# Two-layer encoder mixing attention, gated recurrence and window pooling, two sequences

A Trainium2 kernel in Tile, and a series of changes to it. Each change is traced through the code, then its result is given.

The loop over `n` handles two layers of two sequences. For each one, `hprep_gen` normalises and transposes the input into split F32R tiles `H`, and TensorE projects keys, values and queries through PSUM banks. Then `run` interleaves two generators by a weighted clock: `attn_gen` does scores, softmax, fp16 splitting, DMA transposes and the value product, while `side_gen` does recurrence, pooling, gates and the second query group. Predicates on `QF`, `QT` and `SG` hold `attn_gen` until what it reads has been emitted. Most tiles come from the shared-tag pools `sp`, `hp`, `sm`, `psS` and `psB`; the framework places the semaphores from recorded reads and writes, and `wout_gen` adds the residual.

## The inputs

The reference program's inputs, by name, type and shape:

~~~text
x_prompt: float32 [1, 1024, 1024]
x_sample: float32 [1, 1024, 1024]
c_prompt: float32 [1, 1024]
c_sample: float32 [1, 1024]
ada_w: float32 [2, 1024, 3072]
ada_b: float32 [2, 3072]
norm_pre: float32 [2, 1024]
norm_post: float32 [2, 1024]
w_in: float32 [2, 1024, 2304]
w_out: float32 [2, 1024, 1024]
pool_w: float32 [2, 4, 64, 64]
pool_scale: float32 [2, 256]
q_norm: float32 [2, 64]
k_norm: float32 [2, 64]
conv_w: float32 [2, 4, 256]
conv_b: float32 [2, 256]
rg_wa: float32 [2, 2, 4, 64, 64]
rg_ba: float32 [2, 2, 256]
rg_wx: float32 [2, 2, 4, 64, 64]
rg_bx: float32 [2, 2, 256]
rg_lambda: float32 [2, 2, 256]
~~~

## The kernel

This version passes the check below.

~~~python
from contextlib import ExitStack
import concourse.bass as bass
import concourse.tile as tile
from concourse import mybir
from concourse._compat import with_exitstack
from concourse.masks import make_identity
F32 = mybir.dt.float32
F32R = mybir.dt.float32r
F16 = mybir.dt.float16
I32 = mybir.dt.int32
AF = mybir.ActivationFunctionType
ALU = mybir.AluOpType
AX = mybir.AxisListType
P = 128
D = 1024
T = 1024
NK = D // P
HD = 64
EPS = 1e-6
DEPTH = 2
C_POOL, C_Q, C_K, C_V, C_RG, C_GATE = 0, 256, 768, 896, 1024, 1280
PSHIFT = 9.704060527839234
R_ADAB, R_NPRE, R_NPOST, R_PSC, R_CW, R_CB, R_BA, R_BX, R_LAM = 0, 24, 32, 40, 42, 50, 52, 56, 60
@with_exitstack
def tile_hymba_encoder(
    ctx: ExitStack,
    tc: tile.TileContext,
    x_prompt: bass.AP,
    x_sample: bass.AP,
    c_prompt: bass.AP,
    c_sample: bass.AP,
    ada_w: bass.AP,
    ada_b: bass.AP,
    norm_pre: bass.AP,
    norm_post: bass.AP,
    w_in: bass.AP,
    w_out: bass.AP,
    pool_w: bass.AP,
    pool_scale: bass.AP,
    q_norm: bass.AP,
    k_norm: bass.AP,
    conv_w: bass.AP,
    conv_b: bass.AP,
    rg_wa: bass.AP,
    rg_ba: bass.AP,
    rg_wx: bass.AP,
    rg_bx: bass.AP,
    rg_lambda: bass.AP,
    rope_cos: bass.AP,
    rope_sin: bass.AP,
    edge_rcnt: bass.AP,
    y_prompt: bass.AP,
    y_sample: bass.AP,
    nsl: int = 2 * DEPTH,
):
    nc = tc.nc
    ctx.enter_context(tc.manual_schedule())
    cp = ctx.enter_context(tc.tile_pool(name="cp", bufs=1))
    sp = ctx.enter_context(tc.tile_pool(name="sp", bufs=47))
    hp_ = ctx.enter_context(tc.tile_pool(name="hp", bufs=4))
    sm = ctx.enter_context(tc.tile_pool(name="sm", bufs=12))
    psS = ctx.enter_context(tc.tile_pool(name="psS", bufs=2, space=bass.MemoryType.PSUM))
    psB = ctx.enter_context(tc.tile_pool(name="psB", bufs=4, space=bass.MemoryType.PSUM))
    dr = ctx.enter_context(tc.tile_pool(name="dr", bufs=1, space=bass.MemoryType.DRAM))
    uid = [0]
    def nm(s):
        uid[0] += 1
        return f"{s}_{uid[0]}"
    def slot(shape, dt, name):
        return sp.tile(shape, dt, tag="s", name=nm(name))
    def half(shape, dt, name):
        return hp_.tile(shape, dt, tag="h", name=nm(name))
    def small(n, name, dt=F32):
        return sm.tile([P, n], dt, tag="m", name=nm(name))
    def bank(name):
        return psB.tile([P, 512], F32, tag="b", name=nm(name))
    def act(out, in_, func, **kw):
        nc.scalar.activation(out=out, in_=in_, func=func, **kw)
    def run(*streams):
        live = [[0.0, w, g, None] for w, g in streams]
        while live:
            ready = [z for z in live if z[3] is None or z[3]()]
            z = min(ready, key=lambda z: z[0] / z[1])
            z[3] = None
            try:
                c = next(z[2])
            except StopIteration:
                live.remove(z)
                continue
            if callable(c):
                z[3] = c
            else:
                z[0] += c
    def drain(g):
        run((1.0, g))
    ident = cp.tile([P, P], F32, name="ident")
    make_identity(nc, ident)
    identr = cp.tile([P, P], F32R, name="identr")
    nc.vector.tensor_copy(identr, ident)
    ones1 = cp.tile([1, P], F32, name="ones1")
    nc.vector.memset(ones1, 1.0)
    neghalf = cp.tile([P, 8], F32, name="neghalf")
    nc.vector.memset(neghalf, -0.5)
    edge = cp.tile([P, 2, 2, 8], F32, name="edge")
    junk = cp.tile([P, 1024], mybir.dt.bfloat16, name="junk")
    x_in = [x_prompt[0], x_sample[0]]
    x_out = [y_prompt[0], y_sample[0]]
    x_mid = [dr.tile([T, D], F32, name=nm("xmid")) for _ in range(2)]
    rscr = dr.tile([2, 2, T], F32, name="rscr")
    gscr = dr.tile([2, D], F32, name="gscr")
    def x_src(n):
        return x_in[n % 2] if n < 2 else x_mid[n % 2]
    def x_dst(n):
        return x_mid[n % 2] if n < nsl - 2 else x_out[n % 2]
    PT = {}
    G = {}
    def load_rows(l):
        pr = half([64, P], F32, "prow")
        for r0, n, src in (
            (R_ADAB, 24, ada_b[l].rearrange("(r c) -> r c", c=P)),
            (R_NPRE, 8, norm_pre[l].rearrange("(r c) -> r c", c=P)),
            (R_NPOST, 8, norm_post[l].rearrange("(r c) -> r c", c=P)),
            (R_PSC, 2, pool_scale[l].rearrange("(r c) -> r c", c=P)),
            (R_CW, 8, conv_w[l].rearrange("j (r c) -> (j r) c", c=P)),
            (R_CB, 2, conv_b[l].rearrange("(r c) -> r c", c=P)),
            (R_BA, 4, rg_ba[l].rearrange("z (r c) -> (z r) c", c=P)),
            (R_BX, 4, rg_bx[l].rearrange("z (r c) -> (z r) c", c=P)),
            (R_LAM, 4, rg_lambda[l].rearrange("z (r c) -> (z r) c", c=P)),
        ):
            nc.sync.dma_start(out=pr[r0:r0 + n, :], in_=src)
        ps = bank("prT")
        nc.tensor.transpose(ps[:, :64], pr, ident[:64, :64])
        pt = cp.tile([P, 64], F32, name=f"pt{l}")
        nc.vector.tensor_copy(pt, ps[:, :64])
        PT[l] = pt
    def rg_params(l):
        pt = PT[l]
        lam = pt[:, R_LAM:R_LAM + 4]
        z = small(4, "z")
        nc.vector.tensor_scalar(out=z, in0=lam, scalar1=-1.0, scalar2=0.0, op0=ALU.mult, op1=ALU.max)
        az = small(4, "az")
        act(az, lam, AF.Abs)
        w = small(4, "w")
        act(w, az, AF.Exp, scale=-1.0)
        d = small(4, "d")
        nc.vector.tensor_scalar(out=d, in0=w, scalar1=2.0, scalar2=None, op0=ALU.add)
        nc.vector.reciprocal(out=d, in_=d)
        s = small(4, "s")
        nc.vector.tensor_tensor(out=s, in0=w, in1=d, op=ALU.mult)
        s2 = small(4, "s2")
        nc.vector.tensor_tensor(out=s2, in0=s, in1=s, op=ALU.mult)
        acc = small(4, "acc")
        nc.vector.memset(acc, 1.0 / 19)
        for k in (17, 15, 13, 11, 9, 7, 5, 3, 1):
            nc.vector.tensor_tensor(out=acc, in0=acc, in1=s2, op=ALU.mult)
            nc.vector.tensor_scalar(out=acc, in0=acc, scalar1=1.0 / k, scalar2=None, op0=ALU.add)
        nc.vector.tensor_tensor(out=acc, in0=acc, in1=s, op=ALU.mult)
        sft = small(4, "sft")
        nc.vector.scalar_tensor_tensor(out=sft, in0=acc, scalar=2.0, in1=z, op0=ALU.mult, op1=ALU.add)
        rp = cp.tile([P, 4, 4], F32, name=f"rp{l}")
        nc.vector.tensor_scalar(out=rp[:, 0, :], in0=sft, scalar1=2.0, scalar2=None, op0=ALU.mult)
        nc.vector.tensor_scalar(out=rp[:, 1, :], in0=sft, scalar1=-4.0, scalar2=None, op0=ALU.mult)
        nc.vector.tensor_scalar(out=rp[:, 2, :], in0=pt[:, R_BA:R_BA + 4], scalar1=0.5, scalar2=None, op0=ALU.mult)
        nc.vector.tensor_scalar(out=rp[:, 3, :], in0=pt[:, R_BX:R_BX + 4], scalar1=0.5, scalar2=None, op0=ALU.mult)
        G["rp", l] = rp
    sc = cp.tile([P, NK, 2], F32, name="sc")
    def silu_c():
        cr = half([16, P], F32, "crow")
        nc.sync.dma_start(out=cr[0:8, :], in_=c_prompt[0].rearrange("(r c) -> r c", c=P))
        nc.sync.dma_start(out=cr[8:16, :], in_=c_sample[0].rearrange("(r c) -> r c", c=P))
        ps = bank("cT")
        nc.tensor.transpose(ps[:, :16], cr, ident[:16, :16])
        ct = small(16, "ct")
        nc.vector.tensor_copy(ct, ps[:, :16])
        th = small(16, "th")
        act(th, ct, AF.Tanh, scale=0.5)
        nc.vector.scalar_tensor_tensor(out=th, in0=th, scalar=1.0, in1=ct, op0=ALU.add, op1=ALU.mult)
        nc.vector.tensor_scalar(
            out=sc.rearrange("p k s -> p s k"), in0=th.rearrange("p (s k) -> p s k", s=2),
            scalar1=0.5, scalar2=None, op0=ALU.mult)
    def ada_gen(l):
        mod = cp.tile([P, 24, 2], F32, name=f"mod{l}")
        shift = mod[:, 0:8, :]
        raws = {}
        def load(c):
            raws[c] = slot([P, NK, P], F32, "adaw")
            nc.sync.dma_start(out=raws[c], in_=ada_w[l][:, c * P:(c + 1) * P].rearrange("(k p) f -> p k f", p=P))
        load(0)
        load(1)
        for g in range(6):
            ps = bank("mod")
            for i in range(4):
                c = 4 * g + i
                if c + 2 < 24:
                    load(c + 2)
                raw = raws.pop(c)
                for k in range(NK):
                    nc.tensor.matmul(ps[:, 2 * i:2 * i + 2], raw[:, k, :], sc[:, k, :], start=(k == 0), stop=(k == NK - 1))
                yield 1.7
            nc.vector.tensor_tensor(
                out=mod[:, 4 * g:4 * g + 4, :], in0=ps[:, :8].rearrange("p (c s) -> p c s", s=2),
                in1=PT[l][:, R_ADAB + 4 * g:R_ADAB + 4 * g + 4].unsqueeze(2).broadcast_to([P, 4, 2]), op=ALU.add)
            if g == 3:
                gpre = cp.tile([P, 8, 2], F32, name=f"gpre{l}")
                for s in range(2):
                    nc.vector.scalar_tensor_tensor(
                        out=gpre[:, :, s], in0=mod[:, 8:16, s], scalar=1.0, in1=PT[l][:, R_NPRE:R_NPRE + 8],
                        op0=ALU.add, op1=ALU.mult)
                G["gpre", l], G["shift", l] = gpre, shift
        gpo = cp.tile([P, 8, 2], F32, name=f"gpo{l}")
        for s in range(2):
            nc.vector.tensor_tensor(out=gpo[:, :, s], in0=mod[:, 16:24, s], in1=PT[l][:, R_NPOST:R_NPOST + 8], op=ALU.mult)
            ps = bank("gpT")
            nc.tensor.transpose(ps[:8, :P], gpo[:, :, s], ident)
            gr = half([8, P], F32, "gpr")
            nc.vector.tensor_copy(gr, ps[:8, :P])
            gs = dr.tile([D], F32, name=f"gscr{l}{s}")
            nc.sync.dma_start(out=gs.rearrange("(c p) -> c p", p=P), in_=gr)
            G["gscr", l, s] = gs
        yield 0.5
    def layer_tables(l):
        cosb = slot([P, 8, HD], F32, "cosb")
        sinb = slot([P, 8, HD], F32, "sinb")
        gb = half([P, 2, HD], F32, "gb")
        nc.sync.dma_start(out=cosb, in_=rope_cos.rearrange("(t p) d -> p t d", p=P))
        nc.sync.dma_start(out=sinb, in_=rope_sin.rearrange("(t p) d -> p t d", p=P))
        nc.sync.dma_start(out=gb[:, 0, :], in_=q_norm[l].partition_broadcast(P))
        nc.sync.dma_start(out=gb[:, 1, :], in_=k_norm[l].partition_broadcast(P))
        for i, key in enumerate(("q", "k")):
            tab = slot([P, 2, 8, HD], F32, "tab" + key)
            g = gb[:, i, :]
            nc.gpsimd.tensor_tensor(out=tab[:, 0], in0=cosb, in1=g.unsqueeze(1).broadcast_to([P, 8, HD]), op=ALU.mult)
            for par in range(2):
                nc.gpsimd.tensor_tensor(
                    out=tab[:, 1, :, par::2], in0=sinb[:, :, par::2],
                    in1=g[:, 1 - par::2].unsqueeze(1).broadcast_to([P, 8, HD // 2]), op=ALU.mult)
            G["tab" + key] = tab
    def layer_rgw(l):
        raw = slot([P, 2, 2, 2, P], F32, "rgraw")
        nc.gpsimd.memset(raw.rearrange("p a b c d -> p (a b c d)"), 0.0)
        for kind, src in enumerate((rg_wa, rg_wx)):
            for z in range(2):
                for h in range(2):
                    nc.sync.dma_start(
                        out=raw[64 * h:64 * h + 64, z, kind, :, 64 * h:64 * h + 64],
                        in_=src[l, z].rearrange("(c h) d e -> h d c e", h=2)[h])
        hi = slot([P, 2, 2, 2, P], F32R, "rghi")
        lo = slot([P, 2, 2, 2, P], F32R, "rglo")
        f = "p a b c d -> p (a b c d)"
        act(hi.rearrange(f), raw.rearrange(f), AF.Copy)
        nc.vector.tensor_tensor(out=lo.rearrange(f), in0=raw.rearrange(f), in1=hi.rearrange(f).bitcast(F32), op=ALU.subtract)
        G["rgw"] = (hi, lo)
        pw = cp.tile([P, 2, P], F32, name=f"pw{l}")
        nc.gpsimd.memset(pw.rearrange("p a b -> p (a b)"), 0.0)
        for h in range(2):
            nc.sync.dma_start(
                out=pw[64 * h:64 * h + 64, :, 64 * h:64 * h + 64],
                in_=pool_w[l].rearrange("(c h) d e -> h d c e", h=2)[h])
        G["pw"] = pw
    H = {}
    def hprep_gen(n, j):
        l, s = divmod(n, 2)
        hh = {}
        for part in range(2):
            for kp in range(4):
                hh[part, kp] = None
        xs = []
        ss = small(4, "ss")
        for t in range(4):
            xt = slot([P, D], F32, "xt")
            r0 = (4 * j + t) * P
            nc.sync.dma_start(out=xt, in_=x_src(n)[r0:r0 + P, :])
            xs.append(xt)
        yield 0.1
        for t in range(4):
            act(junk, xs[t], AF.Square, accum_out=ss[:, t:t + 1])
            yield 0.3
        rs = small(4, "rs")
        nc.gpsimd.tensor_scalar(out=rs, in0=ss, scalar1=1.0 / D, scalar2=EPS, op0=ALU.mult, op1=ALU.add)
        nc.gpsimd.tensor_tensor(out=rs, in0=rs, in1=neghalf[:, :4], op=ALU.pow)
        for t in range(4):
            nc.vector.tensor_scalar(out=xs[t], in0=xs[t], scalar1=rs[:, t:t + 1], scalar2=None, op0=ALU.mult)
            yield 0.3
        for kp in range(4):
            hi = slot([P, 2, 512], F32R, "hhi")
            lo = slot([P, 2, 512], F32R, "hlo")
            for kk in range(2):
                k = 2 * kp + kk
                ps = bank("xT")
                for t in range(4):
                    nc.tensor.transpose(ps[:, t * P:(t + 1) * P], xs[t][:, k * P:(k + 1) * P], ident)
                g, b = G["gpre", l][:, k, s:s + 1], G["shift", l][:, k, s:s + 1]
                act(hi[:, kk, :], ps, AF.Identity, scale=g, bias=b)
                hf = half([P, 512], F32, "hf")
                nc.vector.tensor_scalar(out=hf, in0=ps, scalar1=g, scalar2=b, op0=ALU.mult, op1=ALU.add)
                nc.vector.tensor_tensor(out=lo[:, kk, :], in0=hf, in1=hi[:, kk, :].bitcast(F32), op=ALU.subtract)
                yield 0.5
            H[n, j, kp] = (hi, lo)
    def hT(n, j, k):
        hi, lo = H[n, j, k // 2]
        return hi[:, k % 2, :], lo[:, k % 2, :]
    def wsplit_gen(l, c0, ncol, store, key):
        kper = 1024 // ncol
        tiles = []
        raws = []
        for i in range(NK // kper):
            raw = slot([P, kper, ncol], F32, "wraw")
            nc.sync.dma_start(
                out=raw, in_=w_in[l][i * kper * P:(i + 1) * kper * P, c0:c0 + ncol].rearrange("(k p) f -> p k f", p=P))
            raws.append(raw)
        yield 0.1
        for raw in raws:
            hi = slot([P, kper, ncol], F32R, "whi")
            lo = slot([P, kper, ncol], F32R, "wlo")
            act(hi, raw, AF.Copy)
            yield 0.1
            nc.gpsimd.tensor_tensor(out=lo, in0=raw, in1=hi.bitcast(F32), op=ALU.subtract)
            tiles.append((hi, lo))
            yield 0.1
        def get(k):
            hi, lo = tiles[k // kper]
            return hi[:, k % kper, :], lo[:, k % kper, :]
        store[key] = get
    W = {}
    QF = {}
    KF = {}
    VF = {}
    def rope(ps, nh, off, tab, t0, out, extra):
        w = nh * HD
        src = ps.rearrange("p (t c) -> p t c", t=2)[:, :, off:off + w]
        sq = half([P, 2, w], F32, "sq")
        act(sq, src, AF.Square)
        ss = small(8, "qss")
        nc.vector.tensor_reduce(
            out=ss[:, :2 * nh], in_=sq.rearrange("p t (h d) -> p (t h) d", d=HD), axis=AX.X, op=ALU.add)
        rs = small(8, "qrs")
        nc.gpsimd.tensor_scalar(out=rs[:, :2 * nh], in0=ss[:, :2 * nh], scalar1=1.0 / HD, scalar2=EPS, op0=ALU.mult, op1=ALU.add)
        nc.gpsimd.tensor_tensor(out=rs[:, :2 * nh], in0=rs[:, :2 * nh], in1=neghalf[:, :2 * nh], op=ALU.pow)
        if extra != 1.0:
            nc.gpsimd.tensor_scalar(out=rs[:, :2 * nh], in0=rs[:, :2 * nh], scalar1=extra, scalar2=None, op0=ALU.mult)
        t1 = half([P, 2, w], F32, "t1")
        t2 = sq
        for t in range(2):
            sv = src[:, t].rearrange("p (h d) -> p h d", d=HD)
            o1 = t1[:, t].rearrange("p (h d) -> p h d", d=HD)
            o2 = t2[:, t].rearrange("p (h d) -> p h d", d=HD)
            c = tab[:, 0, t0 + t, :].unsqueeze(1)
            nc.vector.tensor_tensor(out=o1, in0=sv, in1=c.broadcast_to([P, nh, HD]), op=ALU.mult)
            for par in range(2):
                sn = tab[:, 1, t0 + t, par::2].unsqueeze(1)
                nc.vector.tensor_tensor(
                    out=o2[:, :, par::2], in0=sv[:, :, 1 - par::2], in1=sn.broadcast_to([P, nh, HD // 2]), op=ALU.mult)
        nc.gpsimd.tensor_tensor(out=t1, in0=t1, in1=t2, op=ALU.add)
        for t in range(2):
            nc.gpsimd.tensor_tensor(
                out=out[:, t].rearrange("p (h d) -> p h d", d=HD), in0=t1[:, t].rearrange("p (h d) -> p h d", d=HD),
                in1=rs[:, t * nh:(t + 1) * nh].unsqueeze(2).broadcast_to([P, nh, HD]), op=ALU.mult)
    def qkv_gen(n, g):
        w = W.pop(("qkv", n, g))
        if g == 0:
            KF[n] = slot([P, 8, P], F32, "kf")
            VF[n] = slot([P, 8, P], F32, "vf")
        for tp in range(4):
            ps = bank("qkv")
            j = tp // 2
            for t in range(2):
                o = ps[:, t * 256:(t + 1) * 256]
                c0 = ((2 * tp + t) % 4) * P
                for k in range(NK):
                    hi, lo = hT(n, j, k)
                    whi, wlo = w(k)
                    nc.tensor.matmul(o, hi[:, c0:c0 + P], whi, start=(k == 0), stop=False)
                    nc.tensor.matmul(o, hi[:, c0:c0 + P], wlo, start=False, stop=False)
                    nc.tensor.matmul(o, lo[:, c0:c0 + P], whi, start=False, stop=(k == NK - 1))
                    if k % 4 == 3:
                        yield 1.3
            if g == 0:
                rope(ps, 2, 0, G["tabk"], 2 * tp, KF[n][:, 2 * tp:2 * tp + 2, :], 0.125)
                act(VF[n][:, 2 * tp:2 * tp + 2, :], ps.rearrange("p (t c) -> p t c", t=2)[:, :, P:256], AF.Copy)
            else:
                if tp % 2 == 0:
                    QF[n, g - 1, tp // 2] = slot([P, 4, 256], F32, "qf")
                t4 = (2 * tp) % 4
                rope(ps, 4, 0, G["tabq"], 2 * tp, QF[n, g - 1, tp // 2][:, t4:t4 + 2, :], 1.0)
            yield 0.1
        QF[n, g] = True
    KT = {}
    QT = {}
    V16 = {}
    VUN = {}
    def transposes(src, dst):
        for hf in range(2):
            ps = bank("T")
            for t in range(4):
                nc.tensor.transpose(ps[:, t * P:(t + 1) * P].bitcast(F32R), src[:, 4 * hf + t, :], identr)
            act(dst[:, hf * 512:(hf + 1) * 512], ps, AF.Copy)
            yield 0.5
    def kprep_gen(n, kv):
        src = KF[n][:, :, kv * HD:(kv + 1) * HD].unsqueeze(2).broadcast_to([P, 8, 2, HD])
        hi = slot([P, 8, P], F32R, "khi")
        lo = slot([P, 8, P], F32R, "klo")
        for d in range(2):
            sl = KF[n][:, :, kv * HD:(kv + 1) * HD]
            act(hi[:, :, d * HD:(d + 1) * HD], sl, AF.Copy)
            nc.vector.tensor_tensor(
                out=lo[:, :, d * HD:(d + 1) * HD], in0=sl, in1=hi[:, :, d * HD:(d + 1) * HD].bitcast(F32), op=ALU.subtract)
        yield 0.1
        k1 = slot([P, T], F32R, "k1")
        k2 = slot([P, T], F32R, "k2")
        yield from transposes(hi, k1)
        yield from transposes(lo, k2)
        KT[n, kv] = (k1, k2)
    def vprep_gen(n):
        vf = VF.pop(n)
        flat = vf.rearrange("p t c -> p (t c)")
        mx = small(1, "vmx")
        nc.vector.tensor_reduce(out=mx, in_=flat, axis=AX.X, op=ALU.max, apply_absolute_value=True)
        ps = bank("vm")
        nc.tensor.transpose(ps[:1, :P], mx, ident)
        m1 = small(1, "vm1")
        nc.vector.tensor_reduce(out=m1[:1, :], in_=ps[:1, :P], axis=AX.X, op=ALU.max)
        nc.vector.tensor_scalar(out=m1[:1, :], in0=m1[:1, :], scalar1=1e-30, scalar2=None, op0=ALU.max)
        nc.tensor.matmul(ps[:, 256:257], ones1, m1[:1, :], start=True, stop=True)
        e = small(1, "ve")
        nc.vector.tensor_copy(e, ps[:, 256:257])
        nc.vector.tensor_single_scalar(out=e.bitcast(I32), in_=e.bitcast(I32), scalar=0x7F800000, op=ALU.bitwise_and)
        r = small(1, "vr")
        nc.vector.reciprocal(out=r, in_=e)
        vun = cp.tile([P, 1], F32, name=f"vun{n}")
        nc.vector.tensor_scalar(out=vun, in0=e, scalar1=0.5 / 16384.0, scalar2=None, op0=ALU.mult)
        VUN[n] = vun
        nc.vector.tensor_scalar(out=flat, in0=flat, scalar1=r, scalar2=16384.0, op0=ALU.mult, op1=ALU.mult)
        yield 0.3
        for kv in range(2):
            v = slot([P, 8, 192], F16, "v16")
            s = vf[:, :, kv * HD:(kv + 1) * HD]
            act(v[:, :, 0:64], s, AF.Copy)
            nc.vector.tensor_tensor(out=v[:, :, 64:128], in0=s, in1=v[:, :, 0:64], op=ALU.subtract)
            nc.vector.tensor_copy(v[:, :, 128:192], v[:, :, 0:64])
            V16[n, kv] = v
        yield 0.1
    def qprep_gen(n, h):
        g, hh = divmod(h, 4)
        qs = slot([P, 8, P], F32R, "qs")
        for j in range(2):
            s = QF[n, g, j][:, :, hh * HD:(hh + 1) * HD]
            o = qs[:, 4 * j:4 * j + 4, :]
            act(o[:, :, 0:64], s, AF.Copy)
            nc.vector.tensor_tensor(out=o[:, :, 64:128], in0=s, in1=o[:, :, 0:64].bitcast(F32), op=ALU.subtract)
        yield 0.1
        qt = slot([P, T], F32R, "qt")
        yield from transposes(qs, qt)
        QT[n, h] = qt
    SG = {}
    YF = {}
    def attn_gen(n):
        units = [(hp, q, e, t) for hp in range(4) for q in range(2) for e in range(2) for t in range(4)]
        U = {}
        pend = []
        SUM = {}
        RB = {}
        O = {}
        def scores(i):
            hp, q, e, t = units[i]
            h = 2 * hp + e
            k1, k2 = KT[n, h // 4]
            qt = QT[n, h][:, (4 * q + t) * P:(4 * q + t + 1) * P]
            S = psS.tile([P, 1024], F32, tag="S", name=nm("S"))
            for f in range(2):
                o = S[:, f * 512:(f + 1) * 512]
                nc.tensor.matmul(o, qt, k1[:, f * 512:(f + 1) * 512], start=True, stop=False)
                nc.tensor.matmul(o, qt, k2[:, f * 512:(f + 1) * 512], start=False, stop=True)
            mx = small(1, "mx")
            nc.vector.tensor_reduce(out=mx, in_=S, axis=AX.X, op=ALU.max, negate=True)
            nc.vector.tensor_scalar(out=mx, in0=mx, scalar1=PSHIFT, scalar2=None, op0=ALU.add)
            if t == 0:
                SUM[hp, q, e] = small(4, "sum")
            p = slot([P, 1024], F32, "p")
            act(p, S, AF.Exp, bias=mx, accum_out=SUM[hp, q, e][:, t:t + 1])
            U[i] = p
        def split(i):
            hp, q, e, t = units[i]
            p = U.pop(i)
            hh = slot([P, 2, 1024], F16, "hh")
            nc.vector.tensor_copy(hh[:, 0, :], p)
            nc.gpsimd.tensor_tensor(out=hh[:, 1, :], in0=p, in1=hh[:, 0, :], op=ALU.subtract)
            if t % 2 == 0:
                U["T", i // 2] = [slot([P, 16, P], F16, "pT"), slot([P, 16, P], F16, "pT")]
            nc.sync.dma_start_transpose(out=U["T", i // 2][t % 2], in_=hh.rearrange("p a s -> p (a s)"))
            if t == 3:
                s4 = SUM.pop((hp, q, e))
                nc.vector.reciprocal(out=s4, in_=s4)
                nc.vector.tensor_scalar(out=s4, in0=s4, scalar1=VUN[n], scalar2=None, op0=ALU.mult)
                nc.sync.dma_start(out=rscr[e, q, :512].rearrange("(t p) -> p t", p=P), in_=s4)
                if e == 0:
                    RB[hp, q] = half([P, 512], F32, "rb")
                nc.sync.dma_start(
                    out=RB[hp, q][64 * e:64 * e + 64, :], in_=rscr[e, q, :512].partition_broadcast(64))
        def pv(i):
            hp, q, e, t = units[i]
            v = V16[n, hp // 2]
            if t == 0:
                O[hp, q, e] = bank("O")
            o = O[hp, q, e]
            pT = U.pop(("T", i // 2))
            a0 = 0 if e == 0 else 64
            for u in range(2):
                c0 = (t + u) * P
                for st in range(7):
                    nc.tensor.matmul(o[:, c0:c0 + P], v[:, st, a0:a0 + P], pT[u][:, st, :], start=(st == 0), stop=False)
                for st in range(8):
                    nc.tensor.matmul(
                        o[64 * e:64 * e + 64, c0:c0 + P], v[:, st, 0:64], pT[u][:, 8 + st, :], start=False, stop=False)
                nc.tensor.matmul(o[:, c0:c0 + P], v[:, 7, a0:a0 + P], pT[u][:, 7, :], start=False, stop=True)
                yield 0.9
            if t == 2:
                tmp = O.setdefault(("tmp", hp, q), None) or half([P, 512], F32, "otmp")
                O["tmp", hp, q] = tmp
                a, b = 64 * e, 64 * (1 - e)
                act(tmp[a:a + 64, :], o[b:b + 64, :], AF.Copy)
                nc.vector.tensor_tensor(out=tmp[a:a + 64, :], in0=o[a:a + 64, :], in1=tmp[a:a + 64, :], op=ALU.add)
                if e == 1:
                    yield lambda: (n, 2 + hp) in SG
                    sg = SG[n, 2 + hp]
                    y = sg[:, q * 512:(q + 1) * 512]
                    nc.gpsimd.tensor_tensor(out=tmp, in0=tmp, in1=RB[hp, q], op=ALU.mult)
                    nc.gpsimd.tensor_tensor(out=y, in0=tmp, in1=y, op=ALU.mult)
                    if q == 1:
                        YF[n, 2 + hp] = sg
        NU = len(units)
        for i in range(NU + 5):
            if i < NU:
                hp, q, e, t = units[i]
                if (q, e, t) == (0, 0, 0) and hp:
                    yield lambda: (n, 2 * hp + 1) in QT
                scores(i)
                yield 0.9
            if 1 <= i <= NU:
                split(i - 1)
                yield 0.1
            if i >= 5 and (i - 5) % 2 == 0:
                yield from pv(i - 5)
            if i < NU and q == 1 and t == 3 and hp < 3:
                yield lambda: (n, (hp + 1) // 2 + 1) in QF
                yield from qprep_gen(n, 2 * hp + 2 + e)
    def chunk_mm(n, w, j):
        ps = bank("ch")
        for k in range(NK):
            hi, lo = hT(n, j, k)
            whi, wlo = w(k)
            nc.tensor.matmul(ps, whi, hi, start=(k == 0), stop=False)
            nc.tensor.matmul(ps, whi, lo, start=False, stop=False)
            nc.tensor.matmul(ps, wlo, hi, start=False, stop=(k == NK - 1))
            if k % 3 == 2:
                yield ps, 1.95
        yield ps, 1.3
    def gate_gen(n, c, w):
        sg = slot([P, T], F32, "sg")
        for j in range(2):
            for ps, cost in chunk_mm(n, w, j):
                yield cost
            th = half([P, 512], F32, "gth")
            act(th, ps, AF.Tanh, scale=0.5)
            nc.vector.scalar_tensor_tensor(
                out=sg[:, j * 512:(j + 1) * 512], in0=th, scalar=1.0, in1=ps, op0=ALU.add, op1=ALU.mult)
            yield 0.1
        SG[n, c] = sg
        if c in (0, 1, 6, 7):
            m = MIX.pop((n, c))
            nc.gpsimd.tensor_tensor(out=sg, in0=m, in1=sg, op=ALU.mult)
            YF[n, c] = sg
            yield 0.2
    MIX = {}
    def pool_gen(n, cc, w):
        l = n // 2
        u = slot([P, T], F32, "pu")
        for j in range(2):
            for ps, cost in chunk_mm(n, w, j):
                yield cost
            act(u[:, j * 512:(j + 1) * 512], ps, AF.Copy)
        tt = nc.gpsimd.tensor_tensor
        s = slot([P, T], F32, "ps2")
        tt(out=s[:, 0:T - 1], in0=u[:, 0:T - 1], in1=u[:, 1:T], op=ALU.add)
        yield 0.4
        win = {2: s}
        wmax = (4, 16)[cc]
        v = 2
        while v < wmax:
            s2 = slot([P, T], F32, "ps")
            p0 = 0 if 2 * v < wmax else 64
            m = T - 2 * v + 1
            tt(out=s2[p0:, 0:m], in0=s[p0:, 0:m], in1=s[p0:, v:v + m], op=ALU.add)
            v *= 2
            s = s2
            win[v] = s
            yield 0.4
        pre = small(16, "pre")
        suf = small(16, "suf")
        nc.vector.tensor_tensor_scan(out=pre, data0=u[:, 0:16], data1=u[:, 0:16], initial=0.0, op0=ALU.add, op1=ALU.bypass)
        nc.vector.tensor_tensor_scan(
            out=suf[:, ::-1], data0=u[:, T - 16:T][:, ::-1], data1=u[:, T - 16:T][:, ::-1], initial=0.0, op0=ALU.add, op1=ALU.bypass)
        diff = slot([P, T], F32, "pdf")
        for g in range(2):
            wd = (2, 4, 8, 16)[2 * cc + g]
            h = wd // 2
            pp = slice(64 * g, 64 * g + 64)
            nc.vector.scalar_tensor_tensor(
                out=diff[pp, h:T - h + 1], in0=win[wd][pp, 0:T - wd + 1], scalar=1.0 / wd, in1=u[pp, h:T - h + 1],
                op0=ALU.mult, op1=ALU.subtract)
            yield 0.3
            nc.vector.tensor_tensor(out=pre[pp, h - 1:2 * h - 1], in0=pre[pp, h - 1:2 * h - 1], in1=edge[pp, cc, 0, 0:h], op=ALU.mult)
            nc.vector.tensor_tensor(out=diff[pp, 0:h], in0=pre[pp, h - 1:2 * h - 1], in1=u[pp, 0:h], op=ALU.subtract)
            if h > 1:
                r = suf[pp, 16 - 2 * h + 1:16 - h]
                nc.vector.tensor_tensor(out=r, in0=r, in1=edge[pp, cc, 1, 0:h - 1], op=ALU.mult)
                nc.vector.tensor_tensor(out=diff[pp, T - h + 1:T], in0=r, in1=u[pp, T - h + 1:T], op=ALU.subtract)
        psc = small(1, "psc")
        nc.vector.tensor_scalar(out=psc, in0=PT[l][:, R_PSC + cc:R_PSC + cc + 1], scalar1=0.5, scalar2=None, op0=ALU.mult)
        m = u
        for j in range(2):
            ps = bank("pmm")
            nc.tensor.matmul(ps, G["pw"][:, cc, :], diff[:, j * 512:(j + 1) * 512], start=True, stop=True)
            act(m[:, j * 512:(j + 1) * 512], ps, AF.Copy, scale=psc)
            yield 0.9
        MIX[n, cc] = m
    def rg_gen(n, cc, w):
        l = n // 2
        pt, rp = PT[l], G["rp", l]
        u = slot([P, T], F32, "ru")
        xc = slot([P, T], F32, "rxc")
        cw = [pt[:, R_CW + 2 * j + cc:R_CW + 2 * j + cc + 1] for j in range(4)]
        for j in range(2):
            for ps, cost in chunk_mm(n, w, j):
                yield cost
            act(u[:, j * 512:(j + 1) * 512], ps, AF.Copy)
            act(xc[:, j * 512:(j + 1) * 512], ps, AF.Identity, scale=cw[2], bias=pt[:, R_CB + cc:R_CB + cc + 1])
        for j, o0, o1, i0 in ((0, 2, T, 0), (1, 1, T, 0), (3, 0, T - 1, 1)):
            nc.vector.scalar_tensor_tensor(
                out=xc[:, o0:o1], in0=u[:, i0:i0 + o1 - o0], scalar=cw[j], in1=xc[:, o0:o1], op0=ALU.mult, op1=ALU.add)
            yield 0.3
        xhi = slot([P, T], F32R, "rxh")
        xlo = slot([P, T], F32R, "rxl")
        act(xhi, xc, AF.Copy)
        nc.gpsimd.tensor_tensor(out=xlo, in0=xc, in1=xhi.bitcast(F32), op=ALU.subtract)
        yield 0.3
        ghi, glo = G["rgw"]
        A, TH, E = {}, {}, {}
        for z in range(2):
            zc = 2 * z + cc
            t = {}
            for kind in range(2):
                t[kind] = slot([P, T], F32, "rt")
                for j in range(2):
                    ps = bank("rg")
                    xs = slice(j * 512, (j + 1) * 512)
                    nc.tensor.matmul(ps, ghi[:, z, kind, cc, :], xhi[:, xs], start=True, stop=False)
                    nc.tensor.matmul(ps, ghi[:, z, kind, cc, :], xlo[:, xs], start=False, stop=False)
                    nc.tensor.matmul(ps, glo[:, z, kind, cc, :], xhi[:, xs], start=False, stop=True)
                    act(t[kind][:, xs], ps, AF.Tanh, scale=0.5, bias=rp[:, 2 + kind, zc:zc + 1])
                    yield 0.7
            a = slot([P, T], F32, "ra")
            act(a, t[0], AF.Exp, scale=rp[:, 1, zc:zc + 1], bias=rp[:, 1, zc:zc + 1])
            act(t[0], t[0], AF.Tanh, scale=rp[:, 0, zc:zc + 1], bias=rp[:, 0, zc:zc + 1])
            nc.vector.scalar_tensor_tensor(out=t[1], in0=t[1], scalar=1.0, in1=xc, op0=ALU.add, op1=ALU.mult)
            A[z], TH[z], E[z] = a, t[0], t[1]
            yield 0.4
        for z in range(2):
            act(TH[z], TH[z], AF.Sqrt)
            yield 0.3
        hs = {}
        for z in range(2):
            nc.vector.scalar_tensor_tensor(out=TH[z], in0=A[z], scalar=1.0, in1=TH[z], op0=ALU.add, op1=ALU.mult)
            nc.gpsimd.tensor_tensor(out=E[z], in0=TH[z], in1=E[z], op=ALU.mult)
            yield 0.3
            r = (lambda ap: ap) if z == 0 else (lambda ap: ap[:, ::-1])
            nc.vector.tensor_tensor_scan(
                out=r(TH[z]), data0=r(A[z]), data1=r(E[z]), initial=0.0, op0=ALU.mult, op1=ALU.add)
            yield 0.4
        m = A[0]
        nc.vector.tensor_tensor(out=m, in0=TH[0], in1=TH[1], op=ALU.add)
        nc.vector.tensor_scalar(out=m, in0=m, scalar1=0.25, scalar2=None, op0=ALU.mult)
        MIX[n, 6 + cc] = m
        yield 0.2
    def side_gen(n):
        l = n // 2
        order = [("rg", 0), ("gate", 2), ("rg", 1), ("pool", 0), ("pool", 1), ("gate", 3), ("q", 2),
                 ("gate", 0), ("gate", 1), ("gate", 6), ("gate", 7), ("gate", 4), ("gate", 5)]
        cols = {"rg": C_RG, "gate": C_GATE, "pool": C_POOL}
        def prep(i):
            kind, c = order[i]
            if kind == "q":
                return wsplit_gen(l, C_Q + 256 * (c - 1), 256, W, ("qkv", n, c))
            return wsplit_gen(l, cols[kind] + P * c, P, W, (kind, n, c))
        yield from prep(0)
        for i, (kind, c) in enumerate(order):
            nxt = prep(i + 1) if i + 1 < len(order) else iter(())
            if kind == "q":
                body = qkv_gen(n, c)
            else:
                body = {"rg": rg_gen, "gate": gate_gen, "pool": pool_gen}[kind](n, c, W.pop((kind, n, c)))
            for cost in body:
                yield cost
                x = next(nxt, None)
                if x is not None:
                    yield x
            yield from nxt
    WO = {}
    YT = {}
    def wo_gen(n):
        l = n // 2
        for k in KORD:
            raw = slot([P, D], F32, "woraw")
            nc.sync.dma_start(out=raw, in_=w_out[l][k * P:(k + 1) * P, :])
            hi = slot([P, D], F32R, "wohi")
            lo = slot([P, D], F32R, "wolo")
            act(hi, raw, AF.Copy)
            nc.gpsimd.tensor_tensor(out=lo, in0=raw, in1=hi.bitcast(F32), op=ALU.subtract)
            WO[n, k] = (hi, lo)
            yield 1.0
    KORD = [0, 1, 2, 3, 6, 7, 4, 5]
    def ysplit_gen(n):
        for k in KORD:
            y = YF.pop((n, k))
            for j in range(2):
                if (n, j, KORD.index(k) // 2) not in YT:
                    YT[n, j, KORD.index(k) // 2] = (slot([P, 2, 512], F32R, "yhi"), slot([P, 2, 512], F32R, "ylo"))
                hi, lo = YT[n, j, KORD.index(k) // 2]
                i = KORD.index(k) % 2
                s = y[:, j * 512:(j + 1) * 512]
                act(hi[:, i, :], s, AF.Copy)
                nc.vector.tensor_tensor(out=lo[:, i, :], in0=s, in1=hi[:, i, :].bitcast(F32), op=ALU.subtract)
                yield 0.5
            YT[n, k] = True
    def wout_mm(n, t, k, S):
        j, c0 = t // 4, (t % 4) * P
        ki = KORD.index(k)
        yhi, ylo = YT[n, j, ki // 2]
        yhi, ylo = yhi[:, ki % 2, c0:c0 + P], ylo[:, ki % 2, c0:c0 + P]
        whi, wlo = WO[n, k]
        first, last = ki == 0, ki == NK - 1
        for f in range(2):
            o = S[:, f * 512:(f + 1) * 512]
            ws = slice(f * 512, (f + 1) * 512)
            nc.tensor.matmul(o, yhi, whi[:, ws], start=first, stop=False)
            nc.tensor.matmul(o, yhi, wlo[:, ws], start=False, stop=False)
            nc.tensor.matmul(o, ylo, whi[:, ws], start=False, stop=last)
    def wout_post(n, t, S, gp):
        xt = slot([P, D], F32, "xres")
        nc.sync.dma_start(out=xt, in_=x_src(n)[t * P:(t + 1) * P, :])
        ss = small(1, "oss")
        act(junk, S, AF.Square, accum_out=ss)
        rs = small(1, "ors")
        nc.gpsimd.tensor_scalar(out=rs, in0=ss, scalar1=1.0 / D, scalar2=EPS, op0=ALU.mult, op1=ALU.add)
        nc.gpsimd.tensor_tensor(out=rs, in0=rs, in1=neghalf[:, :1], op=ALU.pow)
        o = slot([P, D], F32, "ot")
        nc.vector.scalar_tensor_tensor(out=o, in0=S, scalar=rs, in1=gp, op0=ALU.mult, op1=ALU.mult)
        nc.gpsimd.tensor_tensor(out=o, in0=o, in1=xt, op=ALU.add)
        nc.sync.dma_start(out=x_dst(n)[t * P:(t + 1) * P, :], in_=o)
    def wout_gen(n):
        l, s = divmod(n, 2)
        gp = slot([P, D], F32, "gp")
        nc.sync.dma_start(out=gp, in_=G["gscr", l, s].partition_broadcast(P))
        S = [psS.tile([P, 1024], F32, tag="S", name=nm("W")) for _ in range(2)]
        for k in KORD:
            yield lambda: (n, k) in WO and (n, k) in YT
            for t in range(2):
                wout_mm(n, t, k, S[t])
                yield 1.3
        for t in range(2):
            wout_post(n, t, S[t], gp)
        for t in range(2, 8):
            S = psS.tile([P, 1024], F32, tag="S", name=nm("W"))
            for k in KORD:
                wout_mm(n, t, k, S)
                yield 1.3
            wout_post(n, t, S, gp)
        for k in range(NK):
            WO.pop((n, k))
    silu_c()
    load_rows(0)
    nc.sync.dma_start(out=edge, in_=edge_rcnt)
    rg_params(0)
    drain(ada_gen(0))
    layer_tables(0)
    layer_rgw(0)
    drain(hprep_gen(0, 0))
    drain(hprep_gen(0, 1))
    for n in range(nsl):
        l = n // 2
        drain(wsplit_gen(l, C_K, 256, W, ("qkv", n, 0)))
        drain(wsplit_gen(l, C_Q, 256, W, ("qkv", n, 1)))
        drain(qkv_gen(n, 0))
        drain(kprep_gen(n, 0))
        drain(vprep_gen(n))
        drain(qkv_gen(n, 1))
        drain(qprep_gen(n, 0))
        drain(qprep_gen(n, 1))
        drain(kprep_gen(n, 1))
        KF.pop(n)
        run((64 * 2.0, attn_gen(n)), (200.0, side_gen(n)))
        drain(wo_gen(n))
        drain(ysplit_gen(n))
        if n == 1 and nsl > 2:
            load_rows(1)
            rg_params(1)
            drain(ada_gen(1))
            layer_tables(1)
            layer_rgw(1)
        drain(wout_gen(n))
        if n + 1 < nsl:
            drain(hprep_gen(n + 1, 0))
            drain(hprep_gen(n + 1, 1))
_INS = ['x_prompt', 'x_sample', 'c_prompt', 'c_sample', 'ada_w', 'ada_b', 'norm_pre', 'norm_post', 'w_in', 'w_out',
        'pool_w', 'pool_scale', 'q_norm', 'k_norm', 'conv_w', 'conv_b', 'rg_wa', 'rg_ba', 'rg_wx', 'rg_bx', 'rg_lambda']
_OUTS = [((1, 1024, 1024), 'float32'), ((1, 1024, 1024), 'float32')]
def _shape_constants():
    import numpy as np
    f = np.float32
    t = np.arange(T)
    n_f = HD // 4
    inv = (f(10000.0) ** (-np.arange(n_f, dtype=f) / f(n_f))).astype(f)
    ang = np.concatenate([(t // 64).astype(f)[:, None] * inv, (t % 64).astype(f)[:, None] * inv], axis=-1)
    cos = np.repeat(np.cos(ang), 2, axis=-1).astype(f)
    sin = np.repeat(np.sin(ang), 2, axis=-1).astype(f)
    sin[:, 0::2] *= f(-1.0)
    e = np.zeros((P, 2, 2, 8), f)
    for g, w in enumerate((2, 4, 8, 16)):
        cc, p0, h = g // 2, 64 * (g % 2), w // 2
        e[p0:p0 + 64, cc, 0, :h] = f(1.0) / (np.arange(h) + h).astype(f)
        e[p0:p0 + 64, cc, 1, :h - 1] = f(1.0) / (2 * h - 1 - np.arange(h - 1)).astype(f)
    return {"rope_cos": cos, "rope_sin": sin, "edge_rcnt": e}
def kernel(**inputs):
    import numpy as _np
    import concourse.bacc as _bacc
    import concourse.tile as _tile
    from concourse import mybir as _mybir
    from concourse.bass_utils import run_bass_kernel_spmd as _run
    nc = _bacc.Bacc("TRN2", target_bir_lowering=False, num_devices=1)
    arrays, args = {}, []
    every = {name: _np.ascontiguousarray(inputs[name]) for name in _INS}
    every.update(_shape_constants())
    for name, a in every.items():
        arrays[f"in_{name}_dram"] = a
        args.append(nc.dram_tensor(f"in_{name}_dram", a.shape, _mybir.dt.from_np(a.dtype), kind="ExternalInput").ap())
    for i, (shape, dtype) in enumerate(_OUTS):
        dt = _mybir.dt.from_np(_np.dtype(dtype))
        args.append(nc.dram_tensor(f"out_{i}_dram", shape, dt, kind="ExternalOutput").ap())
    with _tile.TileContext(nc) as tc:
        tile_hymba_encoder(tc, *args)
    r = _run(nc, [arrays], core_ids=[0])
    return tuple(r.results[0][f"out_{i}_dram"] for i in range(len(_OUTS)))
~~~

## The check

Each version is built for the chip and then run in the instruction-level simulator with its race detector on. The run must end, and the outputs must be finite and agree with the reference within bounds. A version can fail by a data race (a PSUM bank conflict among them), a semaphore race, a deadlock, NaN or inf, wrong values, a read of memory that it has not written, or a refusal by the build. The simulator fills memory that was never written with NaN and refuses most reads of bytes that still belong to an earlier tile. Tile gives a tile its slot at its first write; tiles of one tag take their slots in the order in which the code first writes them, while other ready work may be reordered; a deadlock over slots is found when the kernel is built.

## Change 1, to the kernel above

~~~diff
--- before.py
+++ after.py
@@ -56,8 +56,8 @@
     nc = tc.nc
     ctx.enter_context(tc.manual_schedule())
     cp = ctx.enter_context(tc.tile_pool(name="cp", bufs=1))
-    sp = ctx.enter_context(tc.tile_pool(name="sp", bufs=47))
-    hp_ = ctx.enter_context(tc.tile_pool(name="hp", bufs=4))
+    sp = ctx.enter_context(tc.tile_pool(name="sp", bufs=46))
+    hp_ = ctx.enter_context(tc.tile_pool(name="hp", bufs=6))
     sm = ctx.enter_context(tc.tile_pool(name="sm", bufs=12))
     psS = ctx.enter_context(tc.tile_pool(name="psS", bufs=2, space=bass.MemoryType.PSUM))
     psB = ctx.enter_context(tc.tile_pool(name="psB", bufs=4, space=bass.MemoryType.PSUM))
@@ -383,7 +383,6 @@
                 t4 = (2 * tp) % 4
                 rope(ps, 4, 0, G["tabq"], 2 * tp, QF[n, g - 1, tp // 2][:, t4:t4 + 2, :], 1.0)
             yield 0.1
-        QF[n, g] = True
     KT = {}
     QT = {}
     V16 = {}
@@ -541,7 +540,7 @@
             if i >= 5 and (i - 5) % 2 == 0:
                 yield from pv(i - 5)
             if i < NU and q == 1 and t == 3 and hp < 3:
-                yield lambda: (n, (hp + 1) // 2 + 1) in QF
+                yield lambda: (n, (hp + 1) // 2, 1) in QF
                 yield from qprep_gen(n, 2 * hp + 2 + e)
     def chunk_mm(n, w, j):
         ps = bank("ch")
~~~

The change sets `sp` to 46 buffers and `hp` to 6, deletes `QF[n, g] = True`, and makes `attn_gen` wait for the key `(n, (hp + 1) // 2, 1)` instead. Two things are to be checked: whether 46 `sp` slots cover all tiles live while `attn_gen` and `side_gen` run together, and whether every `rope` write to that `QF` tile is emitted before `qprep_gen` reads it.

`attn_gen` reaches the waits of `i` = 27 at cost 51.7 of weight 128, ratio 0.40. `side_gen` starts `("q", 2)` at 91.9 of 200, ratio 0.46, so `attn_gen` is already held. At release the `s` tiles are 16 of `H`, 4 tables and gate weights, 4 of `KT`, 2 of `V16`, one `qt`, `p`, three `pT`, 4 of `MIX`, 2 `sg`, 6 weights and 2 `qf`: 45. `qs` is the 46th, and later tiles take slots that its transposes and `pv` free. Slots do not stop the read.

For `hp` = 1 the key is `(n, 1, 1)`. `qkv_gen` stores it at `tp` = 2 together with the slot call; `rope` fills `t` 0 and 1, and `yield 0.1` returns to `run`.

The predicate is true and 0.40 is the smaller ratio, so `qprep_gen(n, 4)` is emitted next. At `j` = 1 it reads all four `t` of `QF[n, g, j][:, :, hh * HD:(hh + 1) * HD]`, while the rope of `tp` = 3 comes four matmul yields later. Positions 2 and 3 still hold an earlier tile's bytes; a chip would take those bytes as queries.

Verdict: it reads memory that it has not written, or goes out of bounds.

Result: the version read memory that it had not written, or went out of bounds.

~~~text
RuntimeError: Attempt to read data for sbuf tensor qf_485_3013 (id: 382) accessed memory that's potentially conflicting with
  - wlo_429_2566 (line 70, id: 338)
~~~

## Change 2, to the kernel above

~~~diff
--- before.py
+++ after.py
@@ -506,7 +506,7 @@
             a0 = 0 if e == 0 else 64
             for u in range(2):
                 c0 = (t + u) * P
-                for st in range(7):
+                for st in range(8):
                     nc.tensor.matmul(o[:, c0:c0 + P], v[:, st, a0:a0 + P], pT[u][:, st, :], start=(st == 0), stop=False)
                 for st in range(8):
                     nc.tensor.matmul(
~~~

The change widens the first matmul loop in `pv` from `range(7)` to `range(8)` and leaves the two statements after it as they were. Two things are to be checked: whether the `start` and `stop` flags still open and close one accumulation group per column block of `o`, and whether each of the eight `st` blocks of `pT[u][:, st, :]` enters that sum exactly once.

`start=(st == 0)` is true once for each `u`, and `stop=True` stands only on the statement that closes the block. The Trainium skill's PSUM page says that a starting matmul clears the written bits of the whole bank, on the quadrants that it writes, but not its data. The column blocks of earlier `u` are already complete then, so they keep their sums. One group per `c0` block is still opened and closed.

The loop now issues `st` = 0 to 7, and its last trip multiplies `v[:, 7, a0:a0 + P]` by `pT[u][:, 7, :]`. The closing statement multiplies the same two operands again. With the eight low-half matmuls the group has 17 matmuls, and the high part of keys 896 to 1023 is added twice, because the written bits are set by then.

The divisor does not follow. `accum_out=SUM[hp, q, e][:, t:t + 1]` adds each of the 1024 probabilities once. Every query of every head therefore carries a second copy of one of its eight key blocks into `YF` chunks 2 to 5, an error far above rounding.

Verdict: it gives wrong values.

Result: the version gave wrong values.

~~~text
output 0 (1, 1024, 1024): relative error 4.550e-02 (under 2e-2 is asked for); farthest at (0, 618, 866): 0.2564612627029419 for 1.1237291097640991
output 1 (1, 1024, 1024): relative error 4.275e-02 (under 2e-2 is asked for); farthest at (0, 246, 743): -2.133774518966675 for -1.2655202150344849
~~~

## Change 3, to the kernel above

~~~diff
--- before.py
+++ after.py
@@ -361,8 +361,9 @@
             KF[n] = slot([P, 8, P], F32, "kf")
             VF[n] = slot([P, 8, P], F32, "vf")
         for tp in range(4):
+            j = tp // 2
+            yield lambda: (n, j, 3) in H
             ps = bank("qkv")
-            j = tp // 2
             for t in range(2):
                 o = ps[:, t * 256:(t + 1) * 256]
                 c0 = ((2 * tp + t) % 4) * P
@@ -491,10 +492,10 @@
                 s4 = SUM.pop((hp, q, e))
                 nc.vector.reciprocal(out=s4, in_=s4)
                 nc.vector.tensor_scalar(out=s4, in0=s4, scalar1=VUN[n], scalar2=None, op0=ALU.mult)
-                nc.sync.dma_start(out=rscr[e, q, :512].rearrange("(t p) -> p t", p=P), in_=s4)
+                nc.gpsimd.dma_start(out=rscr[e, q, :512].rearrange("(t p) -> p t", p=P), in_=s4)
                 if e == 0:
                     RB[hp, q] = half([P, 512], F32, "rb")
-                nc.sync.dma_start(
+                nc.gpsimd.dma_start(
                     out=RB[hp, q][64 * e:64 * e + 64, :], in_=rscr[e, q, :512].partition_broadcast(64))
         def pv(i):
             hp, q, e, t = units[i]
~~~

The change makes `qkv_gen` yield a wait on `(n, j, 3) in H` before each `bank("qkv")`, and moves the two `rscr` transfers in `split` from `nc.sync` to `nc.gpsimd`. Two things are to be checked: whether `run` always has a ready stream when it meets the new wait, and whether each `rscr` row is fully written before its broadcast into `RB` and fully read before its reuse.

`H[n, j, kp]` is stored by `hprep_gen`, whose last trip stores `kp` = 3. Both halves are drained ahead of the loop for `n` = 0 and at the end of each trip for `n + 1`, and no line removes an `H` entry. The predicate is therefore true at its first evaluation, and a callable adds nothing to the clock. A drained `qkv_gen` is ready at once. Inside `run`, `side_gen` passes the callable on by `yield cost`, so it stays ready even while `attn_gen` waits for `(n, 2) in QF`. `min` never gets an empty list.

`rscr` is a pool tile, so the framework records its accesses. The broadcast reads the row that the store from `s4` writes, and it waits for that store's full completion. The next `hp` writes the same row `[e, q]` and waits for the broadcast that read it. The Trainium skill's DMA page says that a shared queue does not order a read behind an earlier write; these semaphore waits order both cases. Both transfers are plain fp32 copies, which the GpSimd queue may issue, and each waits only on instructions emitted earlier.

Verdict: it passes the check.

Result: the version passed the check.

## Change 4, to the kernel above

~~~diff
--- before.py
+++ after.py
@@ -56,8 +56,8 @@
     nc = tc.nc
     ctx.enter_context(tc.manual_schedule())
     cp = ctx.enter_context(tc.tile_pool(name="cp", bufs=1))
-    sp = ctx.enter_context(tc.tile_pool(name="sp", bufs=47))
-    hp_ = ctx.enter_context(tc.tile_pool(name="hp", bufs=4))
+    sp = ctx.enter_context(tc.tile_pool(name="sp", bufs=46))
+    hp_ = ctx.enter_context(tc.tile_pool(name="hp", bufs=6))
     sm = ctx.enter_context(tc.tile_pool(name="sm", bufs=12))
     psS = ctx.enter_context(tc.tile_pool(name="psS", bufs=2, space=bass.MemoryType.PSUM))
     psB = ctx.enter_context(tc.tile_pool(name="psB", bufs=4, space=bass.MemoryType.PSUM))
~~~

The change lowers `sp` from 47 to 46 buffers and raises `hp` from 4 to 6. Two things are to be checked: whether every tile of tag `"s"` can still get a slot at its first write, above all while `attn_gen` and `side_gen` run together, and whether the two resized pools fit in a partition beside `cp` and `sm`.

At even `n`, the larger case, 26 `s` tiles stay during `run`: 16 of `H`, two tables, `rghi`, `rglo`, 4 of `KT`, 2 of `V16`. `attn_gen` adds 2 `qt` and up to 7 in an even `split` (two `p`, `hh`, four `pT`), 6 at its yields. In the first `rg_gen` two `qf` make the base 30; 9 side tiles with 7 give 46, and the tenth exists only while `attn_gen` is in `pv(2)` with 4, giving 44.

In the second, `qprep_gen(n, 3)` has ended those `qf`. `split(16)` at 30.8/128 = 0.2406 comes ahead of the twelfth side tile at 48.2/200 = 0.2410, so 28 + 11 + 7 and then 28 + 12 + 6 both give 46. In `("q", 2)` the side holds 14 while `attn_gen` is held at `i` = 27 with one `qt` and 4 others: 45. `scores(31)` and `pv(30)` free three base tiles before the gates bring the side to 13, so those reach 45 at most. Every first write finds a slot.

An `s` slot has 4096 bytes and an `h` slot 2048. 46 × 4096 + 6 × 2048 is 200704, equal to 47 × 4096 + 4 × 2048, so `cp` and `sm` keep their room.

Verdict: it passes the check.

Result: the version passed the check.

## Change 5, to the kernel above

~~~diff
--- before.py
+++ after.py
@@ -241,7 +241,7 @@
         for kind, src in enumerate((rg_wa, rg_wx)):
             for z in range(2):
                 for h in range(2):
-                    nc.sync.dma_start(
+                    nc.gpsimd.dma_start(
                         out=raw[64 * h:64 * h + 64, z, kind, :, 64 * h:64 * h + 64],
                         in_=src[l, z].rearrange("(c h) d e -> h d c e", h=2)[h])
         hi = slot([P, 2, 2, 2, P], F32R, "rghi")
@@ -253,7 +253,7 @@
         pw = cp.tile([P, 2, P], F32, name=f"pw{l}")
         nc.gpsimd.memset(pw.rearrange("p a b -> p (a b)"), 0.0)
         for h in range(2):
-            nc.sync.dma_start(
+            nc.gpsimd.dma_start(
                 out=pw[64 * h:64 * h + 64, :, 64 * h:64 * h + 64],
                 in_=pool_w[l].rearrange("(c h) d e -> h d c e", h=2)[h])
         G["pw"] = pw
~~~

The change issues the DMAs in `layer_rgw` that fill the blocks of `raw` and `pw` from `nc.gpsimd` instead of `nc.sync`. Two things are to be checked: whether each block's DMA writes only after the `nc.gpsimd.memset` of the same tile has finished, and whether the readers of `raw` and `pw` wait for all of those DMAs to land.

`nc.gpsimd.memset` writes all of `raw`, and eight DMAs then write into it, one for each `kind`, `z` and `h`. Each covers partitions `64 * h:64 * h + 64` and the matching 64 columns, so no two overlap and the off-diagonal zeros remain. `pw` has one memset and two such DMAs. The Trainium skill's GPSIMD page says that consecutive Pool instructions are no barrier between its cores, so the shared queue proves nothing. The framework, however, records a write after a write on the same tile, and each DMA waits for the memset's completion semaphore. That memset is emitted earlier and needs none of these DMAs, so the wait ends.

`act(hi.rearrange(f), raw.rearrange(f), AF.Copy)` and the VectorE subtraction for `lo` read all of `raw`. Their recorded writers are the memset and the eight DMAs, and each DMA counts as done at its full increment. `pool_gen` reads `G["pw"][:, cc, :]` in a TensorE matmul behind both `pw` DMAs. Sources and destinations are fp32, so the GpSimd queue performs plain copies. Every reader sees the finished blocks.

Verdict: it passes the check.

Result: the version passed the check.

## Change 6, to the kernel above

~~~diff
--- before.py
+++ after.py
@@ -90,7 +90,13 @@
             if callable(c):
                 z[3] = c
             else:
-                z[0] += c
+                z[0] += c / z[1]
+    def chain(*gens):
+        for g in gens:
+            if callable(g):
+                g = g()
+            if g is not None:
+                yield from g
     def drain(g):
         run((1.0, g))
     ident = cp.tile([P, P], F32, name="ident")
@@ -127,7 +133,7 @@
             (R_BX, 4, rg_bx[l].rearrange("z (r c) -> (z r) c", c=P)),
             (R_LAM, 4, rg_lambda[l].rearrange("z (r c) -> (z r) c", c=P)),
         ):
-            nc.sync.dma_start(out=pr[r0:r0 + n, :], in_=src)
+            nc.gpsimd.dma_start(out=pr[r0:r0 + n, :], in_=src)
         ps = bank("prT")
         nc.tensor.transpose(ps[:, :64], pr, ident[:64, :64])
         pt = cp.tile([P, 64], F32, name=f"pt{l}")
~~~

The change makes `run` add `c / z[1]` to a stream's clock, adds an uncalled helper `chain`, and moves the `pr` loads in `load_rows` to `nc.gpsimd`. Two things are to be checked: whether the `attn_gen` and `side_gen` interleaving that `run` now produces lets every tile of `sp`, `hp` and `psB` obtain a slot, and whether the transpose of `pr` waits for all nine loads.

`run` still compares `z[0] / z[1]`, so a cost weighs `c` over the squared weight, and `side_gen` advances (200/128)² = 2.44 units per unit of `attn_gen`. In any interleaving each stream holds one `psB` bank, 2 of 4, and `hp` holds at most `rb`, `otmp`, `sq` and `t1`, 4 of 4.

For `sp`, 26 tiles stay and 2 are `qt`. In `("q", 2)` the side holds 13: 4 of `MIX`, 2 `sg`, 6 weights, one `qf`. `split(22)` needs 7, so its `hh` is the 48th tile for 47 slots. That VectorE write waits, but `pv(18)` on TensorE reads only `pT` and `V16` already written, takes no `s` tile, and frees two `pT`. The first writes of `split(23)` and `scores(25)` also reach 48 and get slots from the last matmuls of `("q", 2)`, which end four weight tiles and take no `s` tile; that of `split(28)` reaches 48 and gets one from `pv(24)`. No circle forms.

The nine loads write 24 + 8 + 8 + 2 + 8 + 2 + 4 + 4 + 4 = 64 disjoint rows of `pr`. The transpose reads all 64, so the framework makes it wait for each load's full completion. `chain` is never called.

Verdict: it passes the check.

Result: the version passed the check.
